# A change to a kernel

A Trainium2 kernel in raw Bass. Each change is traced through the code before it is run; then its result is given, and at the end why.

## The inputs

From the reference program:

~~~python
D_MODEL = 1024
BATCH = 1
SEQ = 256
DEPTH = 2
HEAD_DIM = 64
N_MIX_HEADS = 12
SWA_KV_HEADS = 3
SWA_WINDOW = 128
DIL_GROUPS = ((128, 1), (512, 4), (2048, 16))
DIL_HEADS = 4
MAX_DIL = 16
N_MEM = 256
MEM_HEADS = 4
BLOCK = 128
N_BUCKETS = 32
MAX_DISTANCE = 2048
D_FF = 3584
N_EXPERTS = 8
TOP_K = 2
EPS = 1e-5
NEG = -1e30
SWA_IN = N_MIX_HEADS * HEAD_DIM + 2 * SWA_KV_HEADS * HEAD_DIM + MEM_HEADS * HEAD_DIM
DIL_IN = len(DIL_GROUPS) * 3 * DIL_HEADS * HEAD_DIM + MEM_HEADS * HEAD_DIM
SWA_CAT = N_MIX_HEADS * HEAD_DIM + MEM_HEADS * HEAD_DIM
DIL_CAT = DIL_HEADS * HEAD_DIM + MEM_HEADS * HEAD_DIM
kernel_name = "hybrid_swa_sink_dilated_moe_trunk"
_drawn_inputs = setup_inputs
def setup_inputs(seed: int = 0) -> dict:
    key = jax.random.key(seed)
    ks = iter(jax.random.split(key, 32))
    f32 = jnp.float32
    n_even, n_odd = (DEPTH + 1) // 2, DEPTH // 2
    def nrm(shape, scale):
        return jax.random.normal(next(ks), shape, f32) * scale
    def gain(shape):
        return 1.0 + nrm(shape, 0.02)
    d = D_MODEL
    return {
        "x": nrm((BATCH, SEQ, d), 1.0),
        "mem": nrm((BATCH, N_MEM, d), 1.0),
        "rel_bias_table": nrm((N_BUCKETS, N_MIX_HEADS), 0.2),
        "mem_norm": gain((d,)),
        "norm_mix": gain((DEPTH, d)),
        "norm_ffn": gain((DEPTH, d)),
        "final_norm": gain((d,)),
        "swa_w_in": nrm((n_even, d, SWA_IN), d ** -0.5),
        "swa_sinks": nrm((n_even, N_MIX_HEADS), 0.5),
        "swa_w_mem_kv": nrm((n_even, d, 2 * MEM_HEADS * HEAD_DIM), d ** -0.5),
        "swa_w_out": nrm((n_even, SWA_CAT, d), SWA_CAT ** -0.5),
        "dil_w_in": nrm((n_odd, d, DIL_IN), d ** -0.5),
        "dil_w_mem_kv": nrm((n_odd, d, 2 * MEM_HEADS * HEAD_DIM), d ** -0.5),
        "dil_w_out": nrm((n_odd, DIL_CAT, d), DIL_CAT ** -0.5),
        "ffn_gate": nrm((n_even, d, D_FF), d ** -0.5),
        "ffn_up": nrm((n_even, d, D_FF), d ** -0.5),
        "ffn_down": nrm((n_even, D_FF, d), D_FF ** -0.5),
        "router": nrm((n_odd, d, N_EXPERTS), d ** -0.5),
        "moe_gate": nrm((n_odd, N_EXPERTS, d, D_FF), d ** -0.5),
        "moe_up": nrm((n_odd, N_EXPERTS, d, D_FF), d ** -0.5),
        "moe_down": nrm((n_odd, N_EXPERTS, D_FF, d), D_FF ** -0.5),
    }
def setup_inputs(seed=0):
    import zlib
    import numpy as np
    out = dict(_drawn_inputs(seed))
    spreads = {}
    factors = {'mem_norm': 6.672,
     'norm_mix': 5.164,
     'final_norm': 7.513,
     'swa_sinks': 6.37,
     'norm_ffn': 3.579}
    for name, (base, spread) in spreads.items():
        noise = np.random.default_rng([zlib.crc32(name.encode()), seed]).standard_normal(out[name].shape)
        drawn = base * np.exp(spread * noise) if base else spread * noise
        out[name] = __import__('jax').numpy.asarray(drawn.astype(out[name].dtype))
    for name, factor in factors.items():
        out[name] = (out[name] * factor).astype(out[name].dtype)
    return out
~~~

## The kernel

This version passes the check below. Parts that the changes do not touch are left out, as marked.

~~~python
from contextlib import ExitStack
import numpy as np
import concourse.bass as bass
from concourse import mybir
F32 = mybir.dt.float32
F32R = mybir.dt.float32r
I32 = mybir.dt.int32
ACT = mybir.ActivationFunctionType
ALU = mybir.AluOpType
AX = mybir.AxisListType
P = 128
D = 1024
SEQ = 256
TILES = SEQ // P
KT = D // P
DFF = 3584
FCH = 512
# ... lines 18 to 20 left out
HD = 64
NH = 12
MH = 4
ITEMS = NH + MH
# ... lines 25 to 27 left out
RAW = 6
HIS = 4
LOS = 3
UNIT = 2048
SWA_IN = 1408
DIL_IN = 2560
# ... lines 34 to 37 left out
CHUNKS = (
# ... lines 39 to 47 left out
def plan_units():
    first, n, ffn = [], 0, None
    for name, _, rows, _ in CHUNKS:
        if name == "di" and ffn is None:
            ffn, n = n, n + FFN_UNITS
        first.append(n)
        n += rows // 4
# ... lines 55 to 60 stand in the diff
TR0 = [sum(TR_BANKS[:i]) for i in range(len(TR_BANKS) + 1)]
T_MEM, T_MIX0, T_CAT0, T_FFN0, T_MIX1, T_CAT1, T_ROUTE = range(7)
XT_FREE = [0, FIRST[C_SI], FIRST[C_SO], FFN0, FIRST[C_DI], FIRST[C_DO]]
EV_MOE = TILES * STEPS
def t5_bucket(dist):
    d = np.maximum(dist, 0)
    ratio = np.maximum(d, 1).astype(np.float32) / np.float32(16)
    large = 16 + (np.log(ratio).astype(np.float32) / np.float32(np.log(2048 / 16)) * 16).astype(np.int32)
    return np.where(d < 16, d, np.minimum(large, 31))
def shape_constants():
# ... lines 71 to 88 left out
    for n, (most, dil) in enumerate([(127, 1), (128, 1), (512, 4), (2048, 16)]):
        layer, g = (0, 0) if n == 0 else (1, n - 1)
# ... lines 91 to 97 left out
def by_units_in(w, width):
    e, _, cols = w.shape
# ... lines 100 to 105 left out
    return np.ascontiguousarray(np.stack(parts, axis=1)).reshape(-1, P, 4 * width)
# ... lines 107 to 109 left out
def wait(eng, sem, value):
    if not isinstance(value, int) or value > 0:
        eng.wait_ge(sem, value)
def free(ap, *dims):
    return bass.AP(ap.tensor, ap.offset, [list(ap.ap[0])] + [list(d) for d in dims])
def trunk(nc, x, mem, rel_bias_table, mem_norm, norm_mix, norm_ffn, final_norm, swa_w_in, swa_sinks,
# ... lines 116 to 126 left out
    ctx = ExitStack()
    with ctx:
        def sb(name, shape, dt=F32, scope=ctx):
            return scope.enter_context(nc.sbuf_tensor(name, shape, dt))
        def sem(name):
            return ctx.enter_context(nc.semaphore(name))
        raw = sb("raw", [P, RAW, UNIT])
        whi = sb("whi", [P, HIS, UNIT], F32R)
# ... lines 135 to 145 stand in the diff
            memkv = sb("memkv", [P, 2, TILES, 512], scope=until_routing)
        yhi_b = sb("yhi_b", [P, D], F32R)
        ylo_b = sb("ylo_b", [P, D], F32R)
        mats = sb("mats", [P, 5 * P + 112])
        stats = sb("stats", [P, 272])
        ident, anti, before, ones, iota1 = (mats[:, i * P:(i + 1) * P] for i in range(5))
# ... lines 152 to 157 left out
        with ExitStack() as mix:
            proj = sb("proj", [P, TILES, DIL_IN], scope=mix)
            bias = sb("bias", [P, NH, SEQ], scope=mix)
            probs = sb("probs", [P, 3, 512], scope=mix)
            oraw = sb("oraw", [P, TILES, ITEMS, HD], scope=mix)
            sm = sb("sm", [P, 512], scope=mix)
        with ExitStack() as glu:
# ... lines 165 to 177 left out
            both_halves = sb("both_halves", [P, HALF], scope=glu)
            rt = sb("rt", [P, 728], scope=glu)
            rw = sb("rw", [P, KT, NE], scope=glu)
            pos = sb("pos", [P, TILES, COLS], scope=glu)
            comb = sb("comb", [P, TILES, COLS], scope=glu)
            jobs_i = sb("jobs_i", [1, 2 + COLS], I32, scope=glu)
        with ExitStack() as early:
            sb("under_proj", [P, TILES, DIL_IN], scope=early)
            onehot = [sb("onehot0", [33, RLEN], scope=early), sb("onehot1", [99, RLEN], scope=early)]
# ... lines 187 to 192 stand in the diff
        x_in, ident_in, const_in, out_done = sem("x_in"), sem("ident_in"), sem("const_in"), sem("out_done")
        first_in, first_hi, first_lo = sem("first_in"), sem("first_hi"), sem("first_lo")
        mem_in = [sem("mem_in0"), sem("mem_in1")]
        onehot_in, table_in, sink_in, rw_in = sem("onehot_in"), sem("table_in"), sem("sink_in"), sem("rw_in")
# ... lines 197 to 201 left out
        hi_ready, lo_ready, units_done = sem("hi_ready"), sem("lo_ready"), sem("units_done")
# ... lines 203 to 206 left out
        chunk_done, ev_act, ev_dve, y0_done = sem("chunk_done"), sem("ev_act"), sem("ev_dve"), sem("y0_done")
        qkT_done, qk_ready, s_done, nmr_done, nm_ready = (
            sem("qkT_done"), sem("qk_ready"), sem("s_done"), sem("nmr_done"), sem("nm_ready"))
        p_ready, pT_done, pT_ready, o_done, o_out = (
            sem("p_ready"), sem("pT_done"), sem("pT_ready"), sem("o_done"), sem("o_out"))
# ... lines 212 to 226 left out
        silu_b, act_b, thi_b, tlo_b = sem("silu_b"), sem("act_b"), sem("thi_b"), sem("tlo_b")
        pairs_ready, y_half = sem("pairs_ready"), sem("y_half")
        yhi_ready, ylo_ready, sc_done, h_added = sem("yhi_ready"), sem("ylo_ready"), sem("sc_done"), sem("h_added")
        part_sq, part_ms = sem("part_sq"), sem("part_ms")
# ... lines 231 to 237 stand in the diff
            items[0].append((1152 + m * HD, m * HD, 256 + m * HD))
            items[1].append((2304 + m * HD, m * HD, 256 + m * HD))
        def kv(layer, i, t, col):
            src = proj[:, t, col:col + HD] if i < NH else memkv[:, layer, t, col:col + HD]
            return src
        B_U, B_G, B_Y = (0, 1), (2, 3), ((4, 5), (6, 7))
        B_UA, B_GA, B_UB, B_GB = 0, 2, 1, 3
# ... lines 245 to 256 stand in the diff
        def token_banks(op, t):
            n = TR_BANKS[op] // TILES
            return [(t * n + i, i) for i in range(n)]
        def part(x3, half, t):
# ... lines 261 to 263 left out
        def turned(parity):
            half = slice(parity * P, (parity + 1) * P)
# ... lines 266 to 281 left out
        def pair_unit(pair, i):
            return MOE0 + PAIR_UNITS * pair + i + 1
        def two(bank):
            return ps[:, bank, :].rearrange("p (k t) -> p k t", k=2)
# ... lines 286 to 293 stand in the diff
                    return 4 * width
            return UNIT
        @block.sync
        def _(sp):
            for t in range(TILES):
                sp.dma_start(memx[:, t, :], mem[0, t * P:(t + 1) * P, :]).then_inc(mem_in[t], 16)
            def load(c, rounds, src):
                wait(sp, lo_ready, c + RAW * rounds - RAW + 1)
                dst = raw[:, c % RAW, 0:span(c)].rearrange("p (k f) -> p k f", k=src.shape[-2])
                sp.dma_start(dst, src).then_inc(raw_full[c % RAW], 16)
            def chunk_unit(k, i):
                name, width, rows_, off = CHUNKS[k]
# ... lines 306 to 311 left out
            for half in range(2):
                piece = slice(half * 1024, half * 1024 + 1024)
                sp.dma_start(raw[:, 0:1, piece], chunk_unit(0, 0)[:, :, piece]).then_inc((first_in, raw_full[0])[half], 16)
# ... lines 315 to 365 left out
        def _(pool):
# ... lines 367 to 384 left out
            for layer in range(2):
                pool.dma_start(bias_rows[layer], rows[:, layer, :]).then_inc(rows_out, 16)
            pool.wait_ge(rows_out, 32)
            def load_bias(layer):
                b = bias_rows[layer]
                for n in range(3):
# ... lines 391 to 400 stand in the diff
            load_gain(5)
        @block.scalar
        def _(act):
            act.dma_start(mats[:, 0:2 * P], index_mats[:, 0:2 * P]).then_inc(ident_in, 16)
            act.dma_start(gain_rows[:, :], gains[0].rearrange("(k p) -> k p", k=KT)).then_inc(mem_gain_in, 16)
            nxt = [0]
            preloads = [0]
            def cut(c, rounds):
                act.wait_ge(raw_full[c % RAW], 16 * uses(c, rounds))
                wait(act, units_done, c + RAW * rounds - HIS + 1)
                act.activation(whi[:, c % HIS, 0:span(c)], raw[:, c % RAW, 0:span(c)], ACT.Copy).then_inc(hi_ready, 1)
            def cut_upto(n):
                while nxt[0] < n:
                    cut(nxt[0], 0)
                    nxt[0] += 1
# ... lines 416 to 431 left out
            def xT_hi(op, t):
                if (op, t) == (T_FFN0, 0):
                    act.wait_ge(chunk_done, C_SO + 2)
                elif op == T_MIX1:
                    act.wait_ge(units_done, FFN0 + FFN_UNITS - 4)
                elif (op, t) != (T_MIX0, 0):
                    wait(act, units_done, XT_FREE[op])
                for b, half in token_banks(op, t):
                    act.wait_ge(tr_done, TR0[op] + b + 1)
                    act.activation(part(xhi, half, t), four(b), ACT.Copy).then_inc(xhi_ready, 1)
            def mem_hi(half):
                for t in range(TILES):
                    b = 2 * t + half
                    act.wait_ge(tr_done, TR0[T_MEM] + b + 1)
                    for j in range(4):
                        kt = 4 * half + j
                        last = act.activation(xhi[:, kt, t * P:(t + 1) * P], ps[:, b, j * P:(j + 1) * P], ACT.Copy,
                                              scale=mem_gain[:, kt:kt + 1])
# ... lines 450 to 459 stand in the diff
            def attention(layer):
                base = ITEMS * layer
                for n in range(ITEMS + 1):
                    if n < ITEMS and n % 2 == 0:
                        pair = (base + n) // 2
                        act.wait_ge(qkT_done, pair + 1)
                        wait(act, s_done, base + n - 2)
                        act.activation(qk[:, pair % 2, :], ps[:, 0, :], ACT.Copy).then_inc(qk_ready, 1)
                    if n >= 1:
                        i = n - 1
                        bank = score_bank(i)
                        act.wait_ge(nm_ready, base + i + 1)
                        if i >= NH:
                            act.wait_ge(pT_done, base + i - 2)
                        w0 = P if i < NH else SEQ
                        for qb, (a, b) in enumerate([(0, w0), (w0, w0 + SEQ)]):
                            scores = probs[:, i % 3, a:b] if i < NH else ps[:, bank, a:b]
# ... lines 477 to 482 stand in the diff
                        act.activation(sm[:, 128:128 + w], sm[:, 128:128 + w], ACT.Exp).then_inc(fexp_out, 1)
            def glu_silu(t, ev, signal, value, scale=1.0):
                act.wait_ge(signal, value)
                act.activation(silu[:, t, :], ps[:, B_G[t], :], ACT.Silu, scale=scale).then_inc(silu_ready, 1)
            def glu_thi(t, ev, unit, dst):
                act.wait_ge(t_done, ev + 1)
                wait(act, units_done, unit)
                act.activation(dst, ps[:, B_G[t], :].rearrange("p (k t) -> p k t", k=FT), ACT.Copy)\
# ... lines 491 to 494 left out
            act.activation(mem_gain, ps[:, 4, 0:KT], ACT.Copy).then_inc(mem_gain_ready, 1)
# ... lines 496 to 515 left out
            chunk_out(0, memkv[:, 0, 0, :])
            cut_upto(6)
            act.wait_ge(units_done, FIRST[C_SI])
            xT_hi(T_MIX0, 0)
            for layer in range(2):
                act.wait_ge(rows_mm, layer + 1)
                act.activation(rows[:, layer, :], ps[0:NH, 4 + layer, 0:RLEN], ACT.Copy, scale=8.0).then_inc(rows_sb, 1)
            chunk_out(1, memkv[:, 1, 0, :])
# ... lines 524 to 530 stand in the diff
            for t in range(TILES):
                xT_hi(T_CAT0, t)
            preload(ACT.Sqrt)
            cut_upto(FFN0 + 1)
            for t in range(TILES):
                xT_hi(T_FFN0, t)
                cut_upto(FFN0 + 2)
            for t in range(TILES):
                act.wait_ge(ev_dve, DVE_EV[C_SO + 1] - 1 + t)
# ... lines 540 to 567 left out
            cut_upto(FIRST[C_DI] + 1)
            for t in range(TILES):
                xT_hi(T_MIX1, t)
                cut_upto(FIRST[C_DI] + 2)
            for t in range(TILES):
# ... lines 573 to 579 stand in the diff
            cut_upto(MOE0 + 1)
            xT_hi(T_CAT1, 1)
            preload(ACT.Sqrt)
            def route_root(t):
                act.wait_ge(ev_dve, DVE_EV[-1] - 2 + 2 * t)
# ... lines 585 to 613 left out
            def y_hi(odd, b):
                dst = (yhi, yhi_b)[odd]
                act.activation(dst[:, b * 512:(b + 1) * 512], ps[:, B_Y[odd][b], :], ACT.Copy, scale=gate[:, odd:odd + 1])\
                    .then_inc(yhi_ready, 1)
            def large_silu(pair, s, unit):
                act.wait_ge(units_done, unit)
# ... lines 620 to 624 left out
            def sums_of(part, unit):
                act.wait_ge(units_done, unit)
# ... lines 627 to 633 left out
            def experts(pair, first=False, final=False):
                r = ROUNDS * pair
                if not first:
                    act.wait_ge(units_done, pair_unit(pair - 1, PAIR_UNITS - 3))
# ... lines 638 to 641 left out
                    act.wait_ge(units_done, pair_unit(pair - 1, PAIR_UNITS - 1))
# ... lines 643 to 690 left out
            act.wait_ge(units_done, pair_unit(middle + 1, PAIR_UNITS - 3))
# ... lines 692 to 695 left out
            act.wait_ge(units_done, pair_unit(middle + 1, PAIR_UNITS - 1))
# ... lines 697 to 709 left out
        def _(dve):
# ... lines 711 to 716 left out
            def cut(c, rounds):
                dve.wait_ge(hi_ready, c + RAW * rounds + 1)
                wait(dve, units_done, c + RAW * rounds - LOS + 1)
                n = span(c)
                dve.tensor_tensor(wlo[:, c % LOS, 0:n], raw[:, c % RAW, 0:n], whi[:, c % HIS, 0:n].bitcast(F32),
                                  ALU.subtract).then_inc(lo_ready, 1)
            def cut_upto(n):
                while nxt[0] < n:
                    cut(nxt[0], 0)
                    nxt[0] += 1
# ... lines 727 to 731 left out
            def gained(k, t, src, signal, value):
                dve.wait_ge(signal, value)
                wait_gain(k)
                dve.tensor_tensor(hn[:, t, :], src[:, t, :], gain[:, k % 2, :], ALU.mult).then_inc(hn_done, 1)
# ... lines 736 to 738 left out
            def norm(k, t, src):
# ... lines 740 to 742 left out
                dve.scalar_tensor_tensor(hn[:, t, :], src[:, t, :], rstd[:, 2 * k + t:2 * k + t + 1],
                                         gain[:, k % 2, :], ALU.mult, ALU.mult).then_inc(hn_done, 1)
# ... lines 745 to 749 left out
            def mem_lo(half):
                dve.wait_ge(mem_gain_ready, 1)
                for t in range(TILES):
                    b = 2 * t + half
                    dve.wait_ge(xhi_ready, TILES * half + t + 1)
                    for j in range(4):
                        kt = 4 * half + j
                        cols = slice(t * P, (t + 1) * P)
                        last = dve.scalar_tensor_tensor(xlo[:, kt, cols], ps[:, b, j * P:(j + 1) * P],
                                                        mem_gain[:, kt:kt + 1], xhi[:, kt, cols].bitcast(F32),
                                                        ALU.mult, ALU.subtract)
                    last.then_inc(xlo_ready, 1)
# ... lines 762 to 771 stand in the diff
                cols = slice(CHUNKS[c][3], CHUNKS[c][3] + 512)
                if t == 0:
                    dve.wait_ge(chunk_done, c + 1)
                else:
                    dve.wait_ge(units_done, FIRST[c] + CHUNKS[c][2] // 4)
                dve.tensor_tensor(h[:, t, cols], h[:, t, cols], ps[:, chunk_bank(c, t), :], ALU.add)\
                    .then_inc(ev_dve, 1)
            nm = sm[:, 32:64].rearrange("p (q i) -> p q i", q=2)
            den = sm[:, 64:96].rearrange("p (q i) -> p q i", q=2)
            wts = sm[:, 96:128].rearrange("p (q i) -> p q i", q=2)
            def attention(layer, factors, weights):
                base = ITEMS * layer
                for n in range(1, ITEMS + 3):
                    i = n - 1
                    if i < ITEMS:
                        dve.wait_ge(s_done, base + i + 1)
                        bank = score_bank(i)
                        w0 = P if i < NH else SEQ
                        if i < NH:
                            wait(dve, pT_done, base + i - 2)
                            if i == 0:
                                dve.wait_ge(bias_in, 48 * (layer + 1))
# ... lines 794 to 802 left out
                        dve.wait_ge(nmr_done, 2 * (base + i + 1))
                        dve.tensor_scalar(free(sm[:, 32 + i:33 + i], (16, 2)), free(sm[:, i:i + 1], (16, 2)), -0.125,
                                          None, ALU.mult).then_inc(nm_ready, 1)
                    i = n - 3
                    if 0 <= i < ITEMS:
                        dve.wait_ge(pT_done, base + i + 1)
# ... lines 809 to 828 stand in the diff
                es = sm[:, 152:176].rearrange("p (q i) -> p q i", q=2)
                nm2 = sm[:, 176:200].rearrange("p (q i) -> p q i", q=2)
                sink2 = free(sm[:, 256:257], (0, 2), (1, NH))
                dve.wait_ge(sink_in, 16)
                link(dve.tensor_scalar(sm[:, 256:268], sm[:, 496:508], -1.0, None, ALU.mult))
# ... lines 834 to 866 left out
            def glu_scaled(t, ev):
                dve.wait_ge(silu_ready, ev + 1)
                dve.scalar_tensor_tensor(act_h[:, t, :], ps[:, B_U[t], :], rstd[:, 4 + t:5 + t], silu[:, t, :], ALU.mult,
                                         ALU.mult).then_inc(act_ready, 1)
            def glu_mul(t, ev):
                dve.wait_ge(silu_ready, ev + 1)
                dve.tensor_tensor(act_h[:, t, :], ps[:, B_U[t], :], silu[:, t, :], ALU.mult).then_inc(act_ready, 1)
# ... lines 874 to 878 left out
            dve.memset(hn[:, 0, 0:SEQ], 0.0).then_inc(warm_set, 1)
# ... lines 880 to 883 left out
            for j in range(4):
# ... lines 885 to 888 left out
                cols = slice(j * 512, (j + 1) * 512)
                dve.tensor_tensor(wlo[:, 0, cols], raw[:, 0, cols], whi[:, 0, cols].bitcast(F32), ALU.subtract)\
                    .then_inc(first_lo if j < 3 else lo_ready, 1)
# ... lines 892 to 899 left out
                root(1, t)
            chunk_out(0, memkv[:, 0, 1, :])
            cut_upto(6)
# ... lines 903 to 909 stand in the diff
                dve.tensor_tensor(hn[:, t, 0:NH * HD].rearrange("p (i d) -> p i d", i=NH), oraw[:, t, 0:NH, :],
                                  free(sm[:, 96 + 16 * t:97 + 16 * t], (1, NH), (0, HD)), ALU.mult)
                memory_out(0, t, hn[:, t, NH * HD:])
            for t in range(TILES):
                xT_lo(T_CAT0, t)
            cut_upto(FIRST[C_SO + 1] + 2)
            for t in range(TILES):
                chunk_add(C_SO, t)
# ... lines 918 to 951 left out
            def ffn_add(t):
                if t == 0:
                    dve.wait_ge(y0_done, 1)
                else:
                    dve.wait_ge(units_done, FFN0 + FFN_UNITS)
# ... lines 957 to 961 left out
            xT_lo(T_MIX1, 0)
            ffn_add(1)
            gained(3, 1, h, ffn_added, 4)
            cut_upto(FIRST[C_DI] + 2)
# ... lines 966 to 972 stand in the diff
                link(dve.tensor_tensor(oraw[:, t, 0:NH, :], oraw[:, t, 0:NH, :],
                                       free(sm[:, 96 + 16 * t:97 + 16 * t], (1, NH), (0, HD)), ALU.mult))
                o = oraw[:, t, :, :].rearrange("p i d -> p (i d)")
                link(dve.tensor_tensor(hn[:, t, 0:256], o[:, 0:256], o[:, 256:512], ALU.add))
                dve.tensor_tensor(hn[:, t, 0:256], hn[:, t, 0:256], o[:, 512:NH * HD], ALU.add)
# ... lines 978 to 1013 left out
            dve.tensor_tensor(ex, l3, free(top, (1, 2), (0, NE)), ALU.subtract).then_inc(top_in, 1)
# ... lines 1015 to 1036 left out
            def make_pick(t, col):
                dve.tensor_scalar(pick[:, t, 0, :], iota1, pos[:, t, col(0)], None, ALU.is_equal).then_inc(pick_ready, 1)
                dve.tensor_scalar(pick[:, t, 1, :].rearrange("p (r s) -> p r s", r=2), free(iota1[:, 0:1], (0, 2), (1, HALF)),
                                  pos[:, t, col(1)], None, ALU.is_equal).then_inc(pick_ready, 1)
# ... lines 1041 to 1071 left out
            def gather_lo(pair):
                for b in range(4):
# ... lines 1074 to 1076 left out
                    dve.tensor_tensor(xhi[:, k, P + HALF:2 * P], two(B_X[b])[:, :, P + HALF:2 * P],
                                      xhi[:, k, P:P + HALF].bitcast(F32), ALU.subtract).then_inc(gxlo, 1)
# ... lines 1079 to 1091 left out
            def large_mul(pair, s):
                dve.wait_ge(silu_a, STEPS * pair + s + 1)
                dve.tensor_tensor(act_h[:, 0, :], ps[:, B_UA, :], silu[:, 0, :], ALU.mult).then_inc(act_a, 1)
# ... lines 1095 to 1167 left out
            def add_half(b, t):
                cols = slice(b * 512, (b + 1) * 512)
                dve.wait_ge(sc_done, 4 * middle + 4 + 2 * b + t + 1)
                dve.tensor_tensor(h[:, t, cols], h[:, t, cols], ps[:, B_SC_LAST[2 * t + b], :], ALU.add).then_inc(h_added, 1)
# ... lines 1172 to 1181 left out
        def _(pe):
            def three(dst, ahi, alo, bhi, blo, start, stop):
                pe.matmul(dst, ahi, bhi, start=start, stop=False)
                pe.matmul(dst, ahi, blo, start=False, stop=False)
                return pe.matmul(dst, alo, bhi, start=False, stop=stop)
            def keep_warm(bank, n):
                for _ in range(n):
                    pe.matmul(ps[:, bank, 0:SEQ], ident, mats[:, 0:SEQ], start=True, stop=True)
            def transpose_x(op, t):
                turned = op in (T_CAT0, T_CAT1)
                for b, half in token_banks(op, t):
                    for j in range(4):
                        kt = 4 * half + j
                        rows_ = memx if op == T_MEM else hn
                        dst, src = ps[:, b, j * P:(j + 1) * P], rows_[:, t, kt * P:(kt + 1) * P]
# ... lines 1197 to 1201 left out
            def chunk(c, op=None, between=None, by_tile=False, at=0, by_unit=False):
                _, width, rows_, _ = CHUNKS[c]
                if c >= 2:
                    pe.wait_ge(ev_act, ACT_EV[c - 2])
                    pe.wait_ge(ev_dve, DVE_EV[c - 2])
# ... lines 1207 to 1211 left out
                for step, (i, t) in enumerate(order):
                    u = FIRST[c] + i
                    if u > 0:
                        pe.wait_ge(lo_ready, u + 1)
# ... lines 1216 to 1219 left out
                    dst = ps[:, chunk_bank(c, t), 0:width]
                    for j in range(4):
                        kt = 4 * i + j
                        cols = slice(j * width, (j + 1) * width)
                        if u == 0 and j < 3:
                            pe.wait_ge(first_lo, j + 1)
                        elif u == 0:
                            pe.wait_ge(lo_ready, 1)
                        last = three(dst, xhi[:, kt, t * P:(t + 1) * P], xlo[:, kt, t * P:(t + 1) * P],
                                     whi[:, u % HIS, cols], wlo[:, u % LOS, cols], kt == 0, kt == 4 * n_units - 1)
                    if t == TILES - 1:
                        last.then_inc(units_done, 1)
                    elif i == n_units - 1:
# ... lines 1233 to 1241 stand in the diff
                        for t in range(TILES):
                            pe.transpose(ps[:, 0, t * P:(t + 1) * P], proj[:, t, q:q + 2 * HD], anti)
                        for t in range(TILES):
                            if layer == 0 and n < NH:
                                keys = proj[:, t, K2 + n // 4 * 2 * HD:K2 + (n // 4 + 1) * 2 * HD]
                            else:
# ... lines 1248 to 1255 stand in the diff
                        pe.wait_ge(qk_ready, pair + 1)
                        if 2 <= i <= NH:
                            pe.wait_ge(nm_ready, base + i - 1)
                        elif i > NH:
                            pe.wait_ge(p_ready, 2 * (base + i - 1))
                        w0 = P if i < NH else SEQ
                        for qb in range(TILES):
                            nk = w0 if qb == 0 else SEQ
                            for k in range(2):
                                half = slice(k * HD, (k + 1) * HD)
                                dst = ps[:, score_bank(i + k), qb * w0:qb * w0 + nk]
                                last = pe.matmul(dst, qk[half, pair % 2, qb * P:(qb + 1) * P],
# ... lines 1268 to 1275 stand in the diff
                        wait(pe, pT_ready, base + i - 1)
                        for j in range(3 if i < NH else 4):
                            last = pe.transpose(ps[:, 1 + (base + i) % 2, j * P:(j + 1) * P],
                                                probs[:, i % 3, j * P:(j + 1) * P], ident)
                        last.then_inc(pT_done, 1)
# ... lines 1281 to 1295 stand in the diff
            def in_tile(c, rounds, t, bank, half):
                for j in range(4):
                    kt = 4 * half + j
                    cols = slice(j * FCH, (j + 1) * FCH)
                    rows_ = slice(t * P, (t + 1) * P)
                    last = three(ps[:, bank[t], :], xhi[:, kt, rows_], xlo[:, kt, rows_],
                                 whi[:, c % HIS, cols], wlo[:, c % LOS, cols], kt == 0, kt == KT - 1)
                return last
            def unit_in(c, rounds, tiles, bank, half, first_tile_done=None):
                pe.wait_ge(lo_ready, c + RAW * rounds + 1)
# ... lines 1306 to 1309 left out
                last.then_inc(units_done, 1)
            def out_tile(c, t, half, final, both, begin=False):
                hi, lo = both
                for j in range(2):
                    ft = 2 * half + j
                    for b in range(2):
                        cols = slice(j * D + b * 512, j * D + b * 512 + 512)
# ... lines 1317 to 1319 left out
            def unit_out(c, rounds, operands, half, final=False, begin=False):
                pe.wait_ge(lo_ready, c + RAW * rounds + 1)
                for t, both in enumerate(operands):
                    last = out_tile(c, t, half, final, both, begin)
                last.then_inc(units_done, 1)
# ... lines 1325 to 1344 left out
            pe.transpose(ps[:, 4, 0:KT], gain_rows[:, :], ident[0:KT, 0:KT]).then_inc(mem_gain_turned, 1)
# ... lines 1346 to 1358 left out
            pe.wait_ge(ev_act, ACT_EV[0])
            pe.wait_ge(ev_dve, DVE_EV[0])
            for layer in range(2):
                pe.matmul(ps[0:NH, 4 + layer, 0:RLEN], table[layer][:, :], onehot[layer][:, :], start=True, stop=True)\
# ... lines 1363 to 1374 stand in the diff
                transpose_x(op, t)
            keep_warm(4, 3)
            mixed_transposed(0, T_CAT0, 0)
            chunk(C_SO, T_CAT0, lambda: mixed_transposed(0, T_CAT0, 1))
            chunk(C_SO + 1, None, lambda: norm_transposed(2, T_FFN0, 0), True, 2)
            for t in range(TILES):
                for i in range(2):
                    pe.wait_ge(lo_ready, FFN0 + i + 1)
                    pe.wait_ge(xlo_ready, TR0[T_FFN0] + 2 * t + i + 1)
                    last = in_tile(FFN0 + i, 0, t, B_U, i)
                    if t == 1:
                        last.then_inc(units_done, 1)
                    elif i == 0:
# ... lines 1388 to 1403 left out
            for t in range(TILES):
                pe.wait_ge(tlo_ready, EV_MOE - 1 + t)
                for i in range(2):
                    u = FFN0 + FFN_UNITS - 2 + i
                    pe.wait_ge(lo_ready, u + 1)
                    last = out_tile(u, t, i, True, turned_last(t))
                    if t == 1:
                        last.then_inc(units_done, 1)
                    elif i == 1:
                        last.then_inc(y0_done, 1)
# ... lines 1414 to 1424 stand in the diff
            keep_warm(2, 3)
            pe.wait_ge(ev_act, ACT_EV[C_DO - 1])
            pe.wait_ge(ev_dve, DVE_EV[C_DO - 1])
            for t in range(TILES):
                for c in (C_DO, C_DO + 1):
                    u = FIRST[c]
                    pe.wait_ge(lo_ready, u + 1)
                    pe.wait_ge(xlo_ready, TR0[T_CAT1] + t + 1)
                    for kt in range(4):
                        cols = slice(kt * 512, (kt + 1) * 512)
# ... lines 1435 to 1437 left out
                    last.then_inc(chunk_done if t == 0 else units_done, 1)
# ... lines 1439 to 1441 left out
            for t in range(TILES):
# ... lines 1443 to 1446 left out
                for kt in range(KT):
                    if kt % 4 == 0:
                        pe.wait_ge(xtf_ready, 2 * t + kt // 4 + 1)
# ... lines 1450 to 1460 left out
            def gather(pair, first=False):
                pe.wait_ge(pick_ready, 4 * pair + 4)
                for kt in range(KT):
                    dst = ps[:, B_X[kt // 2], kt % 2 * SEQ:(kt % 2 + 1) * SEQ]
# ... lines 1465 to 1511 left out
            def small_in(c, rounds, bank, half):
                pe.wait_ge(lo_ready, c + RAW * rounds + 1)
                for j in range(4):
                    kt = 4 * half + j
                    cols = slice(j * FCH, (j + 1) * FCH)
# ... lines 1517 to 1524 left out
                last.then_inc(units_done, 1)
            def small_products(c, half, j, b, stop, begin=False):
                ft = 2 * half + j
                cols = slice(j * D + b * 512, j * D + b * 512 + 512)
# ... lines 1529 to 1534 left out
            def small_out(c, rounds, half, final=False, begin=False):
                pe.wait_ge(lo_ready, c + RAW * rounds + 1)
# ... lines 1537 to 1539 left out
                last.then_inc(units_done, 1)
            def small_out_by_halves(c, rounds):
                for b in range(2):
                    for i in range(2):
                        pe.wait_ge(lo_ready, c + i + RAW * rounds + 1)
                        for j in range(2):
                            last = small_products(c + i, i, j, b, i == 1 and j == 1)
                        if b == 1:
                            last.then_inc(units_done, 1)
# ... lines 1549 to 1634 left out
_INS = ["x", "mem", "rel_bias_table", "mem_norm", "norm_mix", "norm_ffn", "final_norm", "swa_w_in", "swa_sinks",
        "swa_w_mem_kv", "swa_w_out", "dil_w_in", "dil_w_mem_kv", "dil_w_out", "ffn_gate", "ffn_up", "ffn_down",
        "router", "moe_gate", "moe_up", "moe_down"]
def kernel(**inputs):
    import concourse.bacc as bacc
    from concourse.bass_utils import run_bass_kernel_spmd
# ... lines 1641 to 1646 stand in the diff
        arrays[name] = by_units_in(arrays[name][0], 512)
    arrays["ffn_down"], arrays["moe_down"] = by_units_out(arrays["ffn_down"]), by_units_out(arrays["moe_down"][0])
    arrays["index_mats"], arrays["bias_onehot"] = index_mats, bias_onehot
    args = [nc.dram_tensor(f"in_{name}", a.shape, mybir.dt.from_np(a.dtype), kind="ExternalInput").ap()
            for name, a in arrays.items()]
    out = nc.dram_tensor("out_trunk", (1, SEQ, D), F32, kind="ExternalOutput").ap()
    trunk(nc, *args, out)
    result = run_bass_kernel_spmd(nc, [{f"in_{name}": a for name, a in arrays.items()}], core_ids=[0])
    return result.results[0]["out_trunk"]
~~~

## The check

Each version is built for the chip and then run in the instruction-level simulator with its race detector on. The run must end, and the outputs must be finite and agree with the reference within bounds. A version can fail by a data race, a semaphore race, a deadlock, NaN or inf, wrong values, a read of memory that it has not written, or a refusal by the build. The simulator fills memory that was never written with NaN and refuses most reads of bytes that still belong to an earlier tile.

## Change 1, to the kernel above

~~~diff
--- before.py
+++ after.py
@@ -55,6 +55,14 @@
     return first, ffn, n
 FIRST, FFN0, MOE0 = plan_units()
 C_SI, C_SO, C_DI, C_DO = 2, 5, 7, 12
+FILL = (C_SO - 1, C_DO - 1)
+NEEDED = (10, 12)
+PIECES = [
+    {0: 3, 1: 3, 2: 2, 4: 2, 5: 2, 6: 2, 7: 2},
+    {0: 3, 1: 2, 2: 2, 3: 1, 5: 2, 6: 2, 7: 2, 8: 2},
+]
+EVICT_0, EVICT_1 = (3, 4), (8, 9)
+CUT_FIRST, CUT_SECOND = (5, 6), (11, 12)
 ACT_EV = [sum(CHUNKS[i][0] not in ("so", "do") for i in range(c + 1)) for c in range(len(CHUNKS))]
 DVE_EV = [sum(2 if CHUNKS[i][0] in ("so", "do") else 1 for i in range(c + 1)) for c in range(len(CHUNKS))]
 TR_BANKS = [4, 4, 4, 4, 4, 2, 4]
@@ -135,11 +143,7 @@
         wlo = sb("wlo", [P, LOS, UNIT], F32R)
         h = sb("h", [P, TILES, D])
         hn = sb("hn", [P, TILES, D])
-        with ExitStack() as attending:
-            qk = sb("qk", [P, 2, 512], scope=attending)
         xhi = sb("xhi", [P, KT, SEQ], F32R)
-        with ExitStack() as attending:
-            probsT = sb("probsT", [P, 2, 512], scope=attending)
         xlo = sb("xlo", [P, KT, SEQ], F32R)
         gain = sb("gain", [P, 2, D])
         with ExitStack() as until_routing:
@@ -187,6 +191,7 @@
             table = [sb("table0", [33, NH], scope=early), sb("table1", [99, NH], scope=early)]
             rows = sb("rows", [NH, 2, RLEN], scope=early)
             gain_rows = sb("gain_rows", [KT, P], scope=early)
+        qk, probsT = (gain[:, i, :].rearrange("p (n c) -> p n c", n=2) for i in range(2))
         memx = oraw[:, :, :, :].rearrange("p t i d -> p t (i d)")
         xtf = memkv[:, :, :, :].rearrange("p l t c -> p (l t c)").rearrange("p (k t) -> p k t", k=KT)
         ps = ctx.enter_context(nc.psum_tensor("ps", [P, 8, 512], F32))
@@ -231,7 +236,7 @@
         block = ctx.enter_context(nc.Block())
         items = [[], []]
         for i in range(NH):
-            items[0].append((i * HD, 768 + i // 4 * HD, 960 + i // 4 * HD))
+            items[0].append((384 + i * HD, i // 4 * HD, 192 + i // 4 * HD))
             base = i // 4 * 768 + i % 4 * HD
             items[1].append((base, base + 256, base + 512))
         for m in range(MH):
@@ -245,12 +250,20 @@
         B_X, B_PUT, B_GATE, B_SC, B_SC_LAST = (0, 1, 2, 3), 4, 5, (4, 5, 6, 7), (0, 1, 2, 3)
         B_LG, B_RANK = (4, 6), 5
         def score_bank(i):
-            return 3 + i % 3
+            return (3, 5, 6)[i % 3]
+        O_BANK, FILL_BANK = 7, 4
+        def mixed(i):
+            c0 = i // 2 % 2 * SEQ + i % 2 * HD
+            return [ps[:, O_BANK, c0 + qb * P:c0 + qb * P + HD] for qb in range(TILES)]
+        def mixed_pair(g):
+            return ps[:, O_BANK, g % 2 * SEQ:(g % 2 + 1) * SEQ].rearrange("p (q c) -> p q c", q=2)
         def normed(k, t):
             return 2 * (k - 1) + t + 1
         def source_norm(c):
             return 0 if c < C_SI else 1 if c < C_SO else 3
         def chunk_bank(c, t):
+            if c in FILL:
+                return FILL_BANK
             return 4 + 2 * t + (c - C_DI) % 2 if C_DI <= c < C_DO else 4 + 2 * (c % 2) + t
         def uses(c, rounds):
             return c // RAW + 1 + rounds
@@ -286,8 +299,7 @@
         K2 = SWA_IN
         def keys_twice(t):
             dst = free(proj[:, t, K2:K2 + 1], (2 * HD, 3), (HD, 2), (1, HD))
-            col = 768 - CHUNKS[C_SI + 1][3]
-            return dst, free(ps[:, 4 + 2 * ((C_SI + 1) % 2) + t, col:col + 1], (HD, 3), (0, 2), (1, HD))
+            return dst, free(ps[:, chunk_bank(C_SI, t), 0:1], (HD, 3), (0, 2), (1, HD))
         def span(c):
             for k, (_, width, rows_, _) in enumerate(CHUNKS):
                 if FIRST[k] <= c < FIRST[k] + rows_ // 4:
@@ -391,10 +403,12 @@
                     src = bass.AP(b.tensor, b.offset + 4 * n * RLEN, [[1, P], [RLEN, 4], [1, SEQ]])
                     pool.dma_start(bias[:, 4 * n:4 * n + 4, :], src).then_inc(bias_in, 16)
             load_bias(0)
+            pool.wait_ge(s_done, ITEMS)
             load_gain(2)
+            load_bias(1)
+            pool.wait_ge(o_done, ITEMS)
             load_gain(3)
-            pool.wait_ge(s_done, ITEMS)
-            load_bias(1)
+            pool.wait_ge(s_done, 2 * ITEMS)
             load_gain(4)
             pool.wait_ge(cat_done, 4)
             pool.dma_start(rw[:, :, :], router[0].rearrange("(k p) e -> p k e", p=P)).then_inc(rw_in, 16)
@@ -450,10 +464,11 @@
                     last.then_inc(xhi_ready, 1)
             def chunk_out(c, dst):
                 k = source_norm(c)
-                cut_upto(FIRST[c] + CHUNKS[c][2] // 4 + 2)
+                if c not in FILL:
+                    cut_upto(FIRST[c] + CHUNKS[c][2] // 4 + 2)
                 act.wait_ge(rstd_done, 2 * k + 1)
                 act.wait_ge(chunk_done, c + 1)
-                if c == C_SI + 1:
+                if c == C_SI:
                     act.activation(*keys_twice(0), ACT.Copy, scale=rstd[:, 2 * k:2 * k + 1])
                 act.activation(dst, ps[:, chunk_bank(c, 0), 0:CHUNKS[c][1]], ACT.Copy, scale=rstd[:, 2 * k:2 * k + 1])\
                     .then_inc(ev_act, 1)
@@ -477,6 +492,13 @@
                             act.activation(probs[:, i % 3, a:b], scores, ACT.Exp,
                                            bias=sm[:, 32 + 16 * qb + i:33 + 16 * qb + i], scale=0.125,
                                            accum_out=sm[:, 64 + 16 * qb + i:65 + 16 * qb + i]).then_inc(p_ready, 1)
+                    c = FILL[layer]
+                    if n == EVICT_0[layer]:
+                        chunk_out(c, proj[:, 0, CHUNKS[c][3]:CHUNKS[c][3] + CHUNKS[c][1]])
+                    if n == CUT_FIRST[layer]:
+                        cut_upto(FIRST[c] + 3)
+                    if n == CUT_SECOND[layer]:
+                        cut_upto(FIRST[c] + 4)
                     if n == NH + 2:
                         act.wait_ge(fexp_in, layer + 1)
                         w = 2 * TILES * NH if layer == 0 else TILES * NH
@@ -524,7 +546,7 @@
             xT_hi(T_MIX0, 1)
             chunk_out(C_SI, proj[:, 0, 0:CHUNKS[C_SI][1]])
             preload(ACT.Exp)
-            for c in range(C_SI + 1, C_SO):
+            for c in range(C_SI + 1, FILL[0]):
                 chunk_out(c, proj[:, 0, CHUNKS[c][3]:CHUNKS[c][3] + CHUNKS[c][1]])
             act.wait_ge(rows_out, 32)
             attention(0)
@@ -573,7 +595,7 @@
                 act.wait_ge(ffn_added, 2 * t + 2)
                 norm_root(3, t, h)
             preload(ACT.Exp)
-            for c in range(C_DI, C_DO):
+            for c in range(C_DI, FILL[1]):
                 chunk_out(c, proj[:, 0, CHUNKS[c][3]:CHUNKS[c][3] + CHUNKS[c][1]])
             attention(1)
             xT_hi(T_CAT1, 0)
@@ -762,10 +784,11 @@
             def chunk_out(c, dst):
                 k = source_norm(c)
                 own = rstd[:, 2 * k + 1:2 * k + 2]
-                cut_upto(FIRST[c] + CHUNKS[c][2] // 4 + 2)
+                if c not in FILL:
+                    cut_upto(FIRST[c] + CHUNKS[c][2] // 4 + 2)
                 dve.wait_ge(rstd_done, 2 * k + 2)
                 dve.wait_ge(units_done, FIRST[c] + CHUNKS[c][2] // 4)
-                if c == C_SI + 1:
+                if c == C_SI:
                     dve.tensor_scalar(*keys_twice(1), own, None, ALU.mult)
                 dve.tensor_scalar(dst, ps[:, chunk_bank(c, 1), 0:CHUNKS[c][1]], own, None, ALU.mult).then_inc(ev_dve, 1)
             def chunk_add(c, t):
@@ -809,20 +832,27 @@
                         wait(dve, o_done, base + i - 1)
                         w = 384 if i < NH else 512
                         dve.tensor_copy(probsT[:, i % 2, 0:w], ps[:, 1 + (base + i) % 2, 0:w]).then_inc(pT_ready, 1)
-                    if n in (7, 11, 15):
-                        g = (n - 7) // 4
-                        dve.wait_ge(o_done, 4 * (4 * layer + g + 1))
-                        dve.tensor_copy(oraw[:, :, 4 * g:4 * g + 4, :].rearrange("p q i d -> p q (i d)"),
-                                        ps[:, 6 + g % 2, :].rearrange("p (q c) -> p q c", q=2)).then_inc(o_out, 1)
+                    if n >= 6 and n % 2 == 0 and n - 6 < NH:
+                        g = (n - 6) // 2
+                        dve.wait_ge(o_done, base + 2 * g + 2)
+                        dve.tensor_copy(oraw[:, :, 2 * g:2 * g + 2, :].rearrange("p q i d -> p q (i d)"), mixed_pair(g))\
+                            .then_inc(o_out, 1)
+                    c = FILL[layer]
+                    if n == EVICT_1[layer]:
+                        chunk_out(c, proj[:, 1, CHUNKS[c][3]:CHUNKS[c][3] + CHUNKS[c][1]])
+                    if n == CUT_FIRST[layer]:
+                        cut_upto(FIRST[c] + 3)
+                    if n == CUT_SECOND[layer]:
+                        cut_upto(FIRST[c] + 4)
                     if n == NH + 1:
                         factors()
                 weights()
                 link(dve.reciprocal(wts[:, :, NH:], den[:, :, NH:]))
             def memory_out(layer, t, dst):
                 dve.wait_ge(o_done, 4 * (4 * layer + 4))
-                dve.tensor_tensor(dst.rearrange("p (i d) -> p i d", i=MH),
-                                  ps[:, 7, t * SEQ:(t + 1) * SEQ].rearrange("p (i d) -> p i d", i=MH),
-                                  free(sm[:, 108 + 16 * t:109 + 16 * t], (1, MH), (0, HD)), ALU.mult)\
+                dve.tensor_tensor(dst.rearrange("p (g i d) -> p g i d", g=2, i=2),
+                                  free(ps[:, O_BANK, t * P:t * P + 1], (SEQ, 2), (HD, 2), (1, HD)),
+                                  free(sm[:, 108 + 16 * t:109 + 16 * t], (2, 2), (1, 2), (0, HD)), ALU.mult)\
                     .then_inc(cat_done, 1)
             def factors0():
                 f = sm[:, 128:152].rearrange("p (q i) -> p q i", q=2)
@@ -903,7 +933,7 @@
             xT_lo(T_MIX0, 0)
             chunk_out(1, memkv[:, 1, 1, :])
             xT_lo(T_MIX0, 1)
-            for c in range(C_SI, C_SO):
+            for c in range(C_SI, FILL[0]):
                 chunk_out(c, proj[:, 1, CHUNKS[c][3]:CHUNKS[c][3] + CHUNKS[c][1]])
             attention(0, factors0, weights0)
             for t in range(TILES):
@@ -966,7 +996,7 @@
             xT_lo(T_MIX1, 1)
             for t in range(TILES):
                 root(3, t)
-            for c in range(C_DI, C_DO):
+            for c in range(C_DI, FILL[1]):
                 chunk_out(c, proj[:, 1, CHUNKS[c][3]:CHUNKS[c][3] + CHUNKS[c][1]])
             attention(1, factors1, weights1)
             for t in range(TILES):
@@ -1233,9 +1263,38 @@
                         last.then_inc(chunk_done, 1)
                     if step == at and between is not None:
                         between()
+            def fill(c, piece):
+                t, i, j = piece // 8, piece // 4 % 2, piece % 4
+                width, u, kt = CHUNKS[c][1], FIRST[c] + i, piece % 8
+                if piece == 0:
+                    pe.wait_ge(ev_act, ACT_EV[c - 2])
+                    pe.wait_ge(ev_dve, DVE_EV[c - 2])
+                elif piece == 8:
+                    pe.wait_ge(ev_act, ACT_EV[c])
+                if t == 0 and j == 0:
+                    pe.wait_ge(lo_ready, u + 1)
+                cols, rows_ = slice(j * width, (j + 1) * width), slice(t * P, (t + 1) * P)
+                last = three(ps[:, FILL_BANK, 0:width], xhi[:, kt, rows_], xlo[:, kt, rows_], whi[:, u % HIS, cols],
+                             wlo[:, u % LOS, cols], kt == 0, kt == KT - 1)
+                if t == 1 and j == 3:
+                    last.then_inc(units_done, 1)
+                elif piece == 7:
+                    last.then_inc(chunk_done, 1)
             def attention(layer):
                 base = ITEMS * layer
+                def fill_slot(n):
+                    first = sum(v for k, v in PIECES[layer].items() if k < n)
+                    for piece in range(first, first + PIECES[layer].get(n, 0)):
+                        fill(FILL[layer], piece)
                 for n in range(ITEMS + 4):
+                    if n < 2:
+                        fill_slot(n)
+                    if n == 0:
+                        pe.wait_ge(ev_act, ACT_EV[FILL[layer] - 1])
+                        pe.wait_ge(ev_dve, DVE_EV[FILL[layer] - 1])
+                    if n == NEEDED[layer]:
+                        pe.wait_ge(ev_act, ACT_EV[FILL[layer]])
+                        pe.wait_ge(ev_dve, DVE_EV[FILL[layer]])
                     if n < ITEMS and n % 2 == 0:
                         q, k, _ = items[layer][n]
                         wait(pe, qk_ready, (base + n) // 2)
@@ -1248,8 +1307,6 @@
                                 keys = proj[:, t, k:k + 2 * HD] if n < NH else memkv[:, layer, t, k:k + 2 * HD]
                             last = pe.transpose(ps[:, 0, SEQ + t * P:SEQ + (t + 1) * P], keys, ident)
                         last.then_inc(qkT_done, 1)
-                    if n == 0:
-                        keep_warm(1, 2)
                     i = n - 1
                     if 0 <= i < ITEMS and i % 2 == 0:
                         pair = (base + i) // 2
@@ -1268,8 +1325,8 @@
                                                  qk[half, pair % 2, SEQ:SEQ + nk], start=True, stop=True)
                                 if qb == TILES - 1:
                                     last.then_inc(s_done, 1)
-                        if i == 0:
-                            keep_warm(1, 3)
+                    if n >= 2:
+                        fill_slot(n)
                     i = n - 3
                     if 0 <= i < ITEMS:
                         pe.wait_ge(p_ready, 2 * (base + i + 1))
@@ -1281,15 +1338,13 @@
                     i = n - 4
                     if 0 <= i < ITEMS:
                         pe.wait_ge(pT_ready, base + i + 1)
-                        wait(pe, o_out, 3 * layer + max(i // 4 - 1, 0))
+                        wait(pe, o_out, 6 * layer + max(i // 2 - 1, 0))
                         v = items[layer][i][2]
                         blocks = [[0], [0, 1]] if i < NH else [[0, 1], [0, 1]]
                         j = 0
                         for qb in range(TILES):
                             for m in blocks[qb]:
-                                c0 = qb * SEQ + i % 4 * HD
-                                last = pe.matmul(ps[:, 6 + (base + i) // 4 % 2, c0:c0 + HD],
-                                                 probsT[:, i % 2, j * P:(j + 1) * P], kv(layer, i, m, v),
+                                last = pe.matmul(mixed(i)[qb], probsT[:, i % 2, j * P:(j + 1) * P], kv(layer, i, m, v),
                                                  start=m == 0, stop=m == blocks[qb][-1])
                                 j += 1
                         last.then_inc(o_done, 1)
@@ -1363,12 +1418,9 @@
                     .then_inc(rows_mm, 1)
             pe.wait_ge(rows_sb, 2)
             chunk(C_SI, T_MIX0)
-            for c in range(C_SI + 1, C_SO):
+            for c in range(C_SI + 1, FILL[0]):
                 chunk(c)
             pe.wait_ge(const_in, 16)
-            keep_warm(1, 2)
-            pe.wait_ge(ev_act, ACT_EV[C_SO - 1])
-            pe.wait_ge(ev_dve, DVE_EV[C_SO - 1])
             attention(0)
             def mixed_transposed(layer, op, t):
                 pe.wait_ge(cat_done, 2 * layer + t + 1)
@@ -1414,11 +1466,8 @@
                     if t == 1 and i == 0:
                         norm_transposed(3, T_MIX1, 0)
             chunk(C_DI, T_MIX1, lambda: norm_transposed(3, T_MIX1, 1))
-            for c in range(C_DI + 1, C_DO):
+            for c in range(C_DI + 1, FILL[1]):
                 chunk(c)
-            keep_warm(1, 2)
-            pe.wait_ge(ev_act, ACT_EV[C_DO - 1])
-            pe.wait_ge(ev_dve, DVE_EV[C_DO - 1])
             attention(1)
             keep_warm(2, 2)
             mixed_transposed(1, T_CAT1, 0)
@@ -1641,6 +1690,8 @@
     nc = bacc.Bacc("TRN2", target_bir_lowering=False, num_devices=1)
     index_mats, bias_onehot = shape_constants()
     arrays = {name: np.ascontiguousarray(inputs[name]) for name in _INS}
+    q, kv_, qm = np.split(arrays["swa_w_in"], [768, 1152], axis=2)
+    arrays["swa_w_in"] = np.concatenate([kv_, q, qm], axis=2)
     for name in ("swa_w_in", "swa_w_mem_kv", "swa_w_out", "dil_w_in", "dil_w_mem_kv", "dil_w_out", "ffn_gate", "ffn_up"):
         arrays[name] = by_units_in(arrays[name], 512)
     for name in ("moe_gate", "moe_up"):
~~~

### Trace

1. Hunks in order.
 - Constants: `FILL`=(4,11), `NEEDED`, `PIECES`, eviction and cut slots per layer.
 - SBUF: `qk` and `probsT` leave the `xhi`/`xlo` space and become views of `gain[:,0]` and `gain[:,1]`.
 - `items[0]`: q at 384, k at 0, v at 192.
 - Score banks become (3,5,6); mixed output uses bank 7 only; fill bank is 4.
 - `keys_twice` reads chunk `C_SI` at column 0.
 - Pool: `load_gain(2..4)` and `load_bias(1)` are gated on `s_done`/`o_done`.
 - ACT and DVE: the fill chunk's eviction and cuts move inside `attention`.
 - DVE: `oraw` is evacuated in pairs, and `memory_out` gets new access patterns.
 - PE: `fill`, `fill_slot`, the `NEEDED` waits, the new `o_out` wait; some `keep_warm` calls and pre-attention waits go.
 - Host: `swa_w_in` columns are reordered to kv, q, qm.

2. Do the column numbers agree? The split at 768 and 1152 gives widths 768, 384, 256. After concatenation k is 0..191, v 192..383, q 384..1151, mem q from 1152. `384 + i * HD`, `i // 4 * HD` and `192 + i // 4 * HD` match, and the memory entries at 1152 stay. `keys_twice` reads 192 key columns from bank `chunk_bank(2,t)` = 4+t. They match.

3. Is fill data present before use? Layer 0 chunk 4 holds columns 1024..1407. Item 10's q is 384+640 = 1024, first read at PE n=10, where `NEEDED[0]` waits for `ACT_EV[4]` and `DVE_EV[4]`. Layer 1 chunk 11 holds 2048..2559: v of heads 8..11 (first use i=8 at n=12) and mem q from item 12 (n=12). `NEEDED[1]`=12 covers both.

4. Piece counts. Layer 0: 3+3+2+2+2+2+2 = 16. Layer 1: 3+2+2+1+2+2+2+2 = 16. `units_done` rises at pieces 11 and 15, two units per chunk; `chunk_done` rises at piece 7. These equal the counts that `chunk` gave.

5. Deadlock, layer 0? Piece 7 issues in PE n=2. ACT evicts at n=3, needing `chunk_done` 5 and, ahead of that, `nm_ready` 3, which needs `s_done` 3 from PE n=3. Piece 8 is in PE n=4 and waits for `ACT_EV[4]`; nothing ACT needs at n=3 lies past PE n=3. DVE evicts at n=8, after piece 15 in PE n=7. PE n=10 then waits for that; DVE n=8 needs at most `pT_done` 6 (PE n=8) and `o_done` 4 (PE n=7). No cycle.

6. Layer 1: piece 7 in PE n=3, ACT eviction at n=4, piece 8 in PE n=5. ACT n=4 needs `qkT_done` from PE n=4 and `nm_ready` for item 3, whose scores are in PE n=3. DVE evicts at n=9 after PE n=8, and PE n=12 waits. Again no cycle.

7. Cuts: `chunk_out(3)` runs `cut_upto(FIRST[3]+4)`, which covers both units of chunk 4. `CUT_FIRST` cuts unit FIRST[4]+2; DVE there needs `units_done` FIRST[4], already met. `CUT_SECOND` at n=11 needs FIRST[4]+1, met at piece 11 in PE n=5. Layer 1 has the same shape with slots 6 and 12.

8. Do `qk`/`probsT` collide with gains? Gain 2 goes to slot 0 after `s_done` 16, when the last score matmul has read `qk`. Gain 3 goes to slot 1 after `o_done` 16, the last reader of `probsT`. Gain 4 waits for `s_done` 32, and gain 5 follows `cat_done` 4, which itself follows `o_done` 32. Gain 1 is read by DVE before DVE writes `probsT`, with the transposes and chunks between. `load_gain`'s own lines are left out. The view is [P,2,512] of a 1024-wide slot, so the shape is right.

9. `xhi` must live until the fill ends: `xT_hi(T_CAT0, t)` waits for `units_done` `FIRST[C_SO]`, reached at piece 15. Closed by `XT_FREE[2]`.

10. Removed PE waits on `ACT_EV[C_SO-1]` and `ACT_EV[C_DO-1]`: at n=0 the code now waits for chunk FILL-1, so banks 5, 6 and 7 are free before scores and mixing. Piece 0 runs ahead of that wait in bank 4; `ACT_EV[c-2]` covers chunk 2, and in layer 1 chunk 9, the last users of bank 4. Bank 4 t=0 to t=1 reuse is held by `ACT_EV[c]` at piece 8.

11. Accumulation bits: in bank 7 each qb group of two matmuls runs start then continuation with no other start between, and the fill group is alone in bank 4. The bank-wide clear hurts neither.

12. Bank 7 between PE and DVE. `mixed(i)` gives c0 = `i // 2 % 2 * SEQ + i % 2 * HD`, always in `O_BANK`. Items 0,1 write columns 0..255 (halves per qb), items 2,3 write 256..511. DVE at n=6 runs `dve.wait_ge(o_done, base + 2 * g + 2)`, that is 2, then copies columns 0..255 of bank 7. Is PE kept off bank 7 meanwhile? Its wait is `6 * layer + max(i // 2 - 1, 0)`: for i=2 and i=3 that is 0, no wait. Item 2 needs `pT_ready` 3, given in DVE n=5, before the copy. Item 3 needs `pT_ready` 4, given in DVE n=6 by the `tensor_copy` immediately ahead of this copy. So DVE's read of bank 7 and PE's matmuls of items 2 and 3 into bank 7 have no edge between them in either direction.

13. Disjoint bytes do not save it. The Trainium skill (PSUM page) states that a TensorE write and a VectorE read on one bank and quadrant at once raise `PSUM_COLLISION`, also at disjoint columns, and that guarding goes by bank and quadrant. Both accesses span all 128 partitions. The earlier code alternated whole banks, `6 + (base + i) // 4 % 2`, against `ps[:, 6 + g % 2, :]`, so its one-group lag kept the engines in different banks.

14. Middle trip: items 6,7 (g=3) wait for `o_out` 2, so copy g=1 is done but copy g=2 is not; DVE n=10 reads columns 0..255 while items 6,7 write 256..511. Same overlap. Last: items 14,15 wait for `o_out` 6, all copies done; items 12,13 wait for 5, and copy g=5 may be in flight. Layer 1 repeats it.

15. The rest: `memory_out` reads t*128 + {0,64,256,320}, matching items 12..15, with weights at 108+16t+2g+i. That is right, and `o_done` for all items precedes it. Score banks 3,5,6 are disjoint from 0,1,2,4,7.

16. Weighing: columns, counts, cuts and gain reuse hold. The one fault is the unordered PE write and DVE read of bank 7, first met by items 2 and 3 in layer 0. The byte ranges differ, so values would be right if only bytes were compared; that is the doubt. With bank conflicts counted as races, the run is expected to stop there.

Verdict before the run: it fails with a data race (chance of passing: 30 in 100).

### Result

The version failed with a data race.

~~~text
PsumBankConflict: PSUM bank conflict (core 0): DVE READ(ps) and the earlier PE WRITE(ps) both use PSUM bank 7, partitions 0-31, and nothing orders them: the earlier instruction is PE instruction #328 and engine DVE is only synchronized with PE instructions through #325.
Prior Instruction I-3973 :  PE Matmult out=[dt.float32@ps_set+3968:[[4096, 128], [1, 64]]] in=[dt.float32@proj_set+2752:[[5120, 128], [1, 64]], dt.float32@gain_set+1280:[[2048, 128], [1, 128]]] start_tensor_calc=False stop_tensor_calc=True tile_size=(128, 128) tile_position=(0, 0)  update:S[o_done]++1
Current Instruction I-2113 : DVE TensorCopy wait:S[o_done]>=2 out=[dt.float32@oraw_set:[[2048, 128], [1024, 2], [1, 128]]] in=[dt.float32@ps_set+3584:[[4096, 128], [1, 256]]]  update:S[o_out]++1
~~~

## Trying a fix

Step 12. PE #328 writes `ps_set+3968`, item 2's last matmul; the DVE copy of g=0 reads from `ps_set+3584` and knows PE only through #325, item 1's end. With one `O_BANK`, each pair must wait for the preceding pair's copy; six copies per layer cap that count.

~~~diff
--- before.py
+++ after.py
@@ -1339,5 +1339,5 @@
                     if 0 <= i < ITEMS:
                         pe.wait_ge(pT_ready, base + i + 1)
-                        wait(pe, o_out, 6 * layer + max(i // 2 - 1, 0))
+                        wait(pe, o_out, 6 * layer + min(i // 2, NH // 2))
                         v = items[layer][i][2]
                         blocks = [[0], [0, 1]] if i < NH else [[0, 1], [0, 1]]
~~~

Items 2g+2 and 2g+3 now wait for copy g, so PE writes and DVE reads of bank 7 alternate. The new risk is a cycle: copy g in DVE n=2g+6 needs `pT_done` of item 2g+3, issued in the same PE step but ahead of the new wait, and `o_done` of earlier items only. The cap of six keeps items 14 and 15 satisfiable. A hidden second fault, perhaps in the gain slots, remains possible. Chance of passing: 83 in 100.

The patched version passed the check.

The pass bears out steps 12 and 13; no chip ran the patched version. The patch cures the fault and gives up the overlap of a pair's matmuls with the preceding copy. The cause's "item 1's end" is false: at n=6 DVE has also waited for item 3's `pT_done`, which PE issues later, right before item 2's matmuls. "each pair must wait" is too wide: items 14 and 15 follow a pair without a copy.

## Why change 1 failed

The deciding rule counts bank and quadrant, not bytes: two engines may not be in one bank and quadrant with nothing ordering them. It comes from the message and from the Trainium skill's PSUM page. Before the change, successive groups used banks 6 and 7 in turn, so a lag of one group was safe. A chip would be harmed too if the accesses overlap: that page reports an error and wrong reads even at disjoint columns.

The trace in hindsight. The forecast was right, and steps 12 and 13 decided it. The doubt in step 16, whether a bank conflict on different bytes counts, is settled: it does.

Steps 3 and 7 rest partly on `CHUNKS`, whose lines are left out. Step 8 rests on the hidden lines of `load_gain`, as it says.

The later overlaps of step 14, layer 1 included, were not reached in the failing run, since the check stopped at the first. The lines behind the deadlock, cut, column and gain checks of steps 2 to 9 are kept by the patched version, which passed in the simulator.

To carry over. When PSUM outputs of alternating groups are packed into halves of one bank, check that each matmul is ordered, one way or the other, with every other engine's access to that bank in the same quadrant, not just to its own columns. Where only a lag of one group is kept, successive groups need different banks or different quadrants of one bank.
